# A change to a kernel

A Trainium2 kernel in Tile for eight cores. Each change is traced through the code before it is run; then its result is given, and at the end why.

## The inputs

From the reference program:

~~~python
D_MODEL = 2048
BATCH = 1
SEQ = 256
DEPTH = 2
N_MIXERS = 2
N_A_LAYERS = (DEPTH + 1) // 2
N_B_LAYERS = DEPTH // 2
DA_HEAD_DIM = 128
DA_HEADS = D_MODEL // (2 * DA_HEAD_DIM)
SW_HEAD_DIM = 64
SW_HEADS = D_MODEL // SW_HEAD_DIM
SW_KV_HEADS = SW_HEADS // 8
SW_GROUP = SW_HEADS // SW_KV_HEADS
SW_QKV_WIDTH = (SW_HEADS + 2 * SW_KV_HEADS) * SW_HEAD_DIM
WINDOW = 128
Q_BLOCK = 128
D_FF = 4 * D_MODEL
ROPE_THETA = 10000.0
LN_EPS = 1e-5
ALPHA = (2 * DEPTH) ** 0.25
BETA = (8 * DEPTH) ** -0.25
N_MOD = 6
kernel_name = "hybrid_diffattn_swa_sink_deepnorm_adaln"
_drawn_inputs = setup_float32
def setup_float32(seed: int = 0) -> dict:
    key = jax.random.key(0)
    ks = jax.random.split(key, 24)
    f32 = jnp.float32
    def nrm(k, shape, s):
        return jax.random.normal(k, shape, f32) * s
    D = D_MODEL
    return {
        "x": nrm(ks[0], (BATCH, SEQ, D), 1.0),
        "c": nrm(ks[1], (BATCH, D), 1.0),
        "w_ada": nrm(ks[2], (DEPTH, D, N_MOD * D), 0.2 * D ** -0.5),
        "b_ada": nrm(ks[3], (DEPTH, N_MOD * D), 0.02),
        "ln_mix_g": 1.0 + nrm(ks[4], (DEPTH, D), 0.02),
        "ln_mix_b": nrm(ks[5], (DEPTH, D), 0.02),
        "ln_mlp_g": 1.0 + nrm(ks[6], (DEPTH, D), 0.02),
        "ln_mlp_b": nrm(ks[7], (DEPTH, D), 0.02),
        "w_up": nrm(ks[8], (DEPTH, D, D_FF), D ** -0.5),
        "w_down": nrm(ks[9], (DEPTH, D_FF, D), BETA * D_FF ** -0.5),
        "a_w_qkv": nrm(ks[10], (N_A_LAYERS, D, 3 * D), D ** -0.5),
        "a_w_o": nrm(ks[11], (N_A_LAYERS, D, D), BETA * D ** -0.5),
        "a_lambda_q1": nrm(ks[12], (N_A_LAYERS, DA_HEAD_DIM), 0.1),
        "a_lambda_k1": nrm(ks[13], (N_A_LAYERS, DA_HEAD_DIM), 0.1),
        "a_lambda_q2": nrm(ks[14], (N_A_LAYERS, DA_HEAD_DIM), 0.1),
        "a_lambda_k2": nrm(ks[15], (N_A_LAYERS, DA_HEAD_DIM), 0.1),
        "a_subln_g": 1.0 + nrm(ks[16], (N_A_LAYERS, 2 * DA_HEAD_DIM), 0.02),
        "b_w_qkv": nrm(ks[17], (N_B_LAYERS, D, SW_QKV_WIDTH), D ** -0.5),
        "b_b_qkv": nrm(ks[18], (N_B_LAYERS, SW_QKV_WIDTH), 0.02),
        "b_sinks": nrm(ks[19], (N_B_LAYERS, SW_HEADS), 0.5),
        "b_w_o": nrm(ks[20], (N_B_LAYERS, D, D), BETA * D ** -0.5),
        "b_b_o": nrm(ks[21], (N_B_LAYERS, D), 0.02),
    }
def setup_float32(seed=0):
    import zlib
    import numpy as np
    out = dict(_drawn_inputs(seed))
    spreads = {}
    factors = {'a_lambda_q2': 3.091,
     'a_lambda_k2': 3.1,
     'a_subln_g': 22.42,
     'b_b_qkv': 7.227,
     'b_sinks': 8.0,
     'b_b_o': 3.819}
    for name, (base, spread) in spreads.items():
        noise = np.random.default_rng([zlib.crc32(name.encode()), seed]).standard_normal(out[name].shape)
        drawn = base * np.exp(spread * noise) if base else spread * noise
        out[name] = __import__('jax').numpy.asarray(drawn.astype(out[name].dtype))
    for name, factor in factors.items():
        out[name] = (out[name] * factor).astype(out[name].dtype)
    return out
def setup_inputs():
    return {k: jnp.asarray(v).astype(jnp.bfloat16) for k, v in setup_float32(0).items()}
~~~

## The kernel

This version passes the check below. Parts that the changes do not touch are left out, as marked.

~~~python
import math
import numpy as np
import ml_dtypes
from concourse import mybir, bass
F32 = mybir.dt.float32
BF = mybir.dt.bfloat16
ALU = mybir.AluOpType
ACT = mybir.ActivationFunctionType
AX = mybir.AxisListType.X
EPS = 1e-5
ALPHA = 4.0 ** 0.25
D = 2048
NEG = -1e30
GROUPS = [list(range(8))]
E8 = ("core_a", "core_b", "hbm")
def input_shard_spec():
    col3 = (None, None, E8)
    return {
        "w_up": col3,
        "w_down": (None, E8, None),
        "a_w_o": col3,
        "b_w_o": col3,
        "ln_mix_g": (None, E8),
        "ln_mix_b": (None, E8),
        "b_b_o": (None, E8),
        "b_sinks": (None, E8),
    }
def _tables():
    t = np.arange(256, dtype=np.float64)
    def rope(dim):
        inv = 1.0 / (10000.0 ** (np.arange(0, dim, 2, dtype=np.float64) / dim))
        ang = inv[:, None] * t[None, :]
        c, s = np.cos(ang), np.sin(ang)
        return np.concatenate([c, c], 0), np.concatenate([-s, s], 0)
    ca, sa = rope(128)
    cb, sb = rope(64)
    cb, sb = np.tile(cb, (2, 1)), np.tile(sb, (2, 1))
# ... lines 38 to 43 left out
    dup = np.zeros((128, 128))
    dup[i % 64, i] = 1
    duprot = np.zeros((128, 128))
# ... lines 47 to 53 left out
    return np.concatenate(
        [ident, perm_a, prev, causal, ca, sa, perm_b, dup, duprot, cb / 8, sb / 8, grp, sel], 1
    ).astype(ml_dtypes.bfloat16)
def kernel(tc, ins, outs):
# ... lines 58 to 61 left out
    NA, NB = 1024, 1920
    NSEM = 40
    SYNC = mybir.DependencyInfo(mybir.DependencyClass.Sync, mybir.DependencyReason.DATA)
    sp = nc.sync.partition_id()
    ap_ = nc.scalar.partition_id()
    with (
# ... lines 68 to 73 left out
        tc.psum_pool(name="mm", bufs=4) as pm,
        tc.psum_pool(name="ax", bufs=2) as px,
        tc.psum_pool(name="sc", bufs=2) as psc,
        tc.manual_schedule(engines={mybir.EngineType.PE, mybir.EngineType.Pool, mybir.EngineType.DVE, mybir.EngineType.Activation, mybir.EngineType.SP}),
    ):
        crow = cp.tile([16, 128], BF, name="crow")
        nc.scalar.dma_start(out=crow[:], in_=ins["c"][0].rearrange("(k p) -> k p", p=128))
        cst = cp.tile([128, NB], BF, name="cst")
        csu = cp.tile([128, 256], BF, name="csu")
        nc.scalar.dma_start(out=cst[:, 0:128], in_=table[:, 0:128])
        rowa = cp.tile([12, 256], BF, name="rowa")
        nc.scalar.dma_start(out=rowa[:], in_=ins["b_ada"][:, :].rearrange("l (s n) -> (l s) n", s=6)[:, bass.ds(ap_ * 256, 256)])
        nc.scalar.preload_act_table(ACT.Silu)
        xo = cp.tile([128, 2, 256], BF, name="xo")
        nc.sync.dma_start(out=xo[:], in_=x_in[0][:, bass.ds(sp * 256, 256)].rearrange("(h p) d -> p h d", p=128))
        rowb = cp.tile([8, 256], BF, name="rowb")
        rowc = cp.tile([6, 256], BF, name="rowc")
        nc.vector.memset(rowc[:], 0.0)
        row8 = cp.tile([8, 2, 256], BF, name="row8")
        sink = cp.tile([128, 4], BF, name="sink")
        bq = ins["b_b_qkv"][0]
        def small_loads_b():
            for n, nm in enumerate(("a_lambda_q1", "a_lambda_k1", "a_lambda_q2", "a_lambda_k2")):
                nc.gpsimd.dma_start(out=rowb[n // 2:1 + n // 2, 128 * (n % 2):128 * (n % 2) + 128], in_=ins[nm][:, :])
            nc.gpsimd.dma_start(out=rowb[2:3, :], in_=ins["a_subln_g"][:, :])
            for n, nm in enumerate(("ln_mix_g", "ln_mix_b")):
                nc.gpsimd.dma_start(out=rowb[3 + 2 * n:5 + 2 * n, :], in_=ins[nm][:, :])
            nc.gpsimd.dma_start(out=rowb[7:8, :], in_=ins["b_b_o"][:, :])
        def small_loads_c():
            gp = nc.gpsimd.partition_id()
            for n, nm in enumerate(("ln_mlp_g", "ln_mlp_b")):
                nc.gpsimd.dma_start(out=rowc[2 * n:2 + 2 * n, :], in_=ins[nm][:, bass.ds(gp * 256, 256)])
                nc.gpsimd.dma_start(out=row8[:, n, :], in_=ins[nm][1].rearrange("(c n) -> c n", c=8))
            nc.gpsimd.dma_start(out=rowc[4:5, :], in_=bq[bass.ds(gp * 256, 256)].unsqueeze(0))
            nc.gpsimd.dma_start(out=rowc[5:6, 0:64], in_=bq[bass.ds((gp // 2) * 64 + 2048, 64)].unsqueeze(0))
            nc.gpsimd.dma_start(out=rowc[5:6, 64:128], in_=bq[bass.ds((gp // 2) * 64 + 2304, 64)].unsqueeze(0))
            nc.gpsimd.dma_start(out=sink[:], in_=ins["b_sinks"][0].partition_broadcast(128))
        queue = []
        WINDOW = 5
        units = {}
        def throttled(i):
            if len(queue) >= WINDOW:
                tc.add_manual_dep(i.ins, queue[-WINDOW].ins.name, SYNC, reason="throttle")
            queue.append(i)
        W = {}
        def load(srcs, shape, key):
            t = wp.tile([128, 4096], BF, name="wt", tag="w")
            v = t[:].rearrange("p (a b) -> p a b", b=shape)
            part = 1024 // shape
            for a0 in range(4):
                for n, (s, c0, c1) in enumerate(srcs):
                    sl = slice(a0 * part, a0 * part + part)
                    i = nc.sync.dma_start(out=v[:, sl, c0:c1], in_=s[:, sl, :])
                    throttled(i)
                    if n == 0:
                        units[key + (a0,)] = i
            W[key] = v
        def kview(w):
            return w.rearrange("(k p) n -> p k n", p=128)
        def load_ada(l, s):
            v = kview(ins["w_ada"][l])
            load([(v[:, :, bass.ds(sp * 256 + 2048 * s, 256)], 0, 256)], 256, ("ada", l, s))
# ... lines 136 to 139 left out
        def load_mlp_up(l):
            v = kview(ins["w_up"][l])
            for n in range(4):
                load([(v[:, :, 256 * n:256 * n + 256], 0, 256)], 256, ("up", l, n))
        def load_mlp_down(l):
            v = kview(ins["w_down"][l])
            for n in range(4):
                load([(v[:, :, 512 * n:512 * n + 512], 0, 512)], 512, ("dn", l, n))
# ... lines 148 to 178 left out
        perm_b = cst[:, 1024:1152]
        dup = cst[:, 1152:1280]
        duprot = cst[:, 1280:1408]
        tCB, tSB = cst[:, 1408:1664], cst[:, 1664:1920]
        warm = cp.tile([128, 4], F32, name="warm")
        nc.vector.memset(warm[:], 0.0)
        ones = cp.tile([128, 128], BF, name="ones")
        nc.vector.memset(ones[:], 1.0)
        onesd = cp.tile([128, 2], BF, name="onesd")
        nc.vector.memset(onesd[:], 1.0 / D)
        epst = cp.tile([128, 1], F32, name="epst")
        nc.vector.memset(epst[:], EPS)
        pc = px.tile([128, 1024], BF, name="pc", tag="ax")
        nc.tensor.transpose(pc[:, 0:16], crow[:], ident[0:16, 0:16])
        cact = cp.tile([128, 16], BF, name="cact")
        nc.scalar.activation(cact[:], pc[:, 0:16], ACT.Silu)
        nc.scalar.preload_act_table_set("natural_log_exp_and_others")
        xT = cp.tile([128, 2, 2, 128], BF, name="xT")
        p = pm.tile([128, 2, 2, 128], BF, name="ptx", tag="mm")
# ... lines 198 to 201 left out
        pt = px.tile([128, 1024], BF, name="pt", tag="ax")
        for j in range(2):
            nc.tensor.transpose(pt[:, 12 * j:12 * j + 12], rowa[:, 128 * j:128 * j + 128], ident[0:12, 0:12])
        cola = cp.tile([128, 2, 12], F32, name="cola")
        nc.vector.tensor_copy(cola[:].rearrange("p a b -> p (a b)"), pt[:, 0:24])
        def ada_b(l, s):
            return cola[:, :, 6 * l + s]
        mod = {}
        def ada(l, s):
            ada_mm(l, s)()
        def ada_mm(l, s):
            w = W["ada", l, s]
            p = px.tile([128, 512], F32, name="pada", tag="ax")
            for j in range(2):
                for k in range(16):
                    nc.tensor.matmul(p[:, j:j + 1], w[:, k, 128 * j:128 * j + 128], cact[:, k:k + 1], start=(k == 0), stop=(k == 15))
            def finish():
                m = cp.tile([128, 2], F32, name=f"mod{l}{s}")
                if s in (1, 2, 4, 5):
                    nc.vector.scalar_tensor_tensor(m[:], p[:, 0:2], 1.0, ada_b(l, s), ALU.add, ALU.add)
                else:
                    nc.vector.tensor_tensor(m[:], p[:, 0:2], ada_b(l, s), ALU.add)
                mod[l, s] = m
            return finish
        HOLDS = [
            (("qkv0", 1, 0), ("h", 0, 1)),
# ... lines 228 to 236 left out
        def dest(shape, name, dt=BF):
            return cp.tile(shape, dt, name=name)
        shared = {}
        distinct = []
        for h in range(2):
            bo = dest([128, 8, 256], f"bo{h}")
            wd = 264 if h == 0 else 260
            bu = dest([128, 8, wd], f"bu{h}")
            br = dest([128, 8, 64], f"br{h}")
# ... lines 246 to 257 left out
        with tc.collective(replica_groups=GROUPS, shared_outs=[t[:] for t in distinct], sems=NSEM) as cc:
            sems = list(cc.sems)
            def send(key, src, **kw):
                d = shared[key]
                s = sems.pop()
                cc.remote_dma_broadcast_einops(d, src, remote_sem=s, **kw)
                cc.wait_inc(s, 16, acquire=[d])
            AG = dict(repeat="R p f -> S p R f")
            A2A = dict(rearrange="R p S f -> S p R f")
            send("warm", warm[:], **AG)
            small_loads_b()
            ev = {}
            ada(0, 1)
            ada(0, 0)
            for h in range(2):
                pay = payp.tile([128, 264], BF, name="payh", tag=f"pay{h}")
                for j in range(2):
                    ev["h", 0, h] = nc.vector.tensor_scalar(pay[:, 128 * j:128 * j + 128], xT[:, h, j, :], mod[0, 1][:, j:j + 1], mod[0, 0][:, j:j + 1], ALU.mult, ALU.add)
                send(("h", 0, h), pay[:, 0:256], **AG)
            load_rest()
            small_loads_c()
            def columns(rows, n, name):
                pt = px.tile([128, 1024], BF, name="pt" + name, tag="ax")
                for j in range(2):
                    nc.tensor.transpose(pt[:, n * j:n * j + n], rows[:, 128 * j:128 * j + 128], ident[0:n, 0:n])
                c = cp.tile([128, 2, n], F32, name="col" + name)
                nc.vector.tensor_copy(c[:].rearrange("p a b -> p (a b)"), pt[:, 0:2 * n])
                return c
            colb = columns(rowb, 8, "b")
            mix_g, mix_b = [[colb[:, :, 3 + 2 * n + l] for l in range(2)] for n in range(2)]
            bo_col = colb[:, :, 7]
            lam_init = 0.8 - 0.6 * math.exp(-0.3 * 0)
            lpf = cp.tile([128, 2], F32, name="lpf")
            onesf = cp.tile([128, 128], F32, name="onesf")
            nc.vector.memset(onesf[:], 1.0)
            nc.vector.tensor_tensor(lpf[:], colb[:, 0, 0:2], colb[:, 1, 0:2], ALU.mult)
            pl = px.tile([128, 512], F32, name="pl", tag="ax")
            nc.tensor.matmul(pl[:, 0:2], onesf[:], lpf[:], start=True, stop=True)
            lex = cp.tile([128, 2], F32, name="lex")
            nc.scalar.activation(lex[:], pl[:, 0:2], ACT.Exp)
            nlam = cp.tile([128, 1], F32, name="nlam")
            nc.vector.tensor_scalar(nlam[:], lex[:, 1:2], lex[:, 0:1], lam_init, ALU.subtract, ALU.subtract)
            gsub = cp.tile([128, 2], F32, name="gsub")
# ... lines 301 to 303 left out
            k0 = cp.tile([128, 2, 256], BF, name="k0")
            scale_a = 128 ** -0.5
            rot0 = {}
            def qkv0(h):
                d = shared["h", 0, h]
                for m in range(2):
                    qs = tp.tile([128, 2, 128], BF, name="qs", tag="qs", bufs=4)
                    p = pm.tile([128, 2, 128], F32, name="pqk", tag="mm")
                    for n in range(2):
                        for k in range(16):
                            nc.tensor.matmul(p[:, n, :], W["qkv0", m][:, k, 128 * n:128 * n + 128], d[:, k // 2, (k % 2) * 128:(k % 2) * 128 + 128], start=(k == 0), stop=(k == 15))
                    nc.scalar.activation(qs[:], p[:], ACT.Copy, scale=scale_a if m == 0 else 1.0)
                    rot0[h, m] = qs
                    yield
                pv = pm.tile([128, 512], F32, name="pv", tag="mm")
                for k in range(16):
                    nc.tensor.matmul(pv[:, 0:256], d[:, k // 2, (k % 2) * 128:(k % 2) * 128 + 128], W["qkv0", 2][:, k, :], start=(k == 0), stop=(k == 15))
                vt = cp.tile([128, 256], BF, name=f"vt{h}")
                nc.scalar.copy(vt[:], pv[:, 0:256])
                vtok[h] = vt
                yield
            def rope0(h, m):
                hs = slice(h * 128, h * 128 + 128)
                qs = rot0[h, m]
                pr = pm.tile([128, 2, 128], F32, name="prot", tag="mm")
                nc.tensor.matmul(pr[:], perm_a, qs[:], start=True, stop=True)
                t1 = tp.tile([128, 2, 128], BF, name="t1", tag=f"t1{m}")
                t2 = tp.tile([128, 2, 128], BF, name="t2", tag=f"t2{m}")
                nc.vector.tensor_tensor(t1[:], qs[:], tCA[:, hs].unsqueeze(1).to_broadcast([128, 2, 128]), ALU.mult)
                nc.vector.tensor_tensor(t2[:], pr[:], tSA[:, hs].unsqueeze(1).to_broadcast([128, 2, 128]), ALU.mult)
                if m == 0:
                    qk[h] = (t1, t2)
                else:
                    nc.vector.tensor_tensor(k0[:, :, hs], t1[:], t2[:], ALU.add)
            def attn0(h):
                nk = h + 1
                ks = slice(0, 128 * nk)
                s = psc.tile([128, 2, 256], F32, name="s", tag="s")
                for c in range(2):
                    for n in range(2):
                        nc.tensor.matmul(s[:, c, ks], qk[h][n][:, c, :], k0[:, c, ks], start=(n == 0), stop=False)
                    nc.tensor.matmul(s[:, c, h * 128:h * 128 + 128], ident, causal, start=False, stop=True)
                mx = tp.tile([128, 2], F32, name="mx")
                nc.vector.tensor_reduce(mx[:], s[:, 0:2, ks], AX, ALU.max, negate=True)
                e = tp.tile([128, 2, 256], BF, name="e", tag="e")
                sm = tp.tile([128, 2], F32, name="sm")
# ... lines 350 to 352 left out
                rc = tp.tile([128, 3], F32, name="rc")
                nc.vector.reciprocal(rc[:, 0:2], sm[:])
                nc.vector.tensor_scalar(rc[:, 2:3], rc[:, 1:2], nlam[:], None, ALU.mult)
                a = tp.tile([128, 256], BF, name="a")
                nc.vector.tensor_scalar(a[:, ks], e[:, 0, ks], rc[:, 0:1], None, ALU.mult)
                nc.vector.scalar_tensor_tensor(a[:, ks], e[:, 1, ks], rc[:, 2:3], a[:, ks], ALU.mult, ALU.add)
                pt_ = px.tile([128, 1024], BF, name="pat", tag="ax")
                for b in range(nk):
                    nc.tensor.transpose(pt_[:, b * 128:b * 128 + 128], a[:, b * 128:b * 128 + 128], ident)
                aT = tp.tile([128, 256], BF, name="aT")
                nc.vector.tensor_copy(aT[:, ks], pt_[:, ks])
                yield
                po = pm.tile([128, 512], F32, name="po", tag="mm")
                for b in range(nk):
                    nc.tensor.matmul(po[:, 0:256], aT[:, b * 128:b * 128 + 128], vtok[b][:], start=(b == 0), stop=(b == nk - 1))
                sq = tp.tile([128, 256], BF, name="sq")
                rs = tp.tile([128, 1], F32, name="rs")
                nc.scalar.activation(sq[:], po[:, 0:256], ACT.Square, scale=1.0 / 16.0, accum_out=rs[:])
                nc.scalar.activation(rs[:], rs[:], ACT.Ln, bias=epst[:])
                nc.scalar.activation(rs[:], rs[:], ACT.Exp, scale=-0.5)
                on = tp.tile([128, 256], BF, name="on")
                nc.scalar.activation(on[:], po[:, 0:256], ACT.Copy, scale=rs[:])
                yield
                pt_ = px.tile([128, 1024], BF, name="pot", tag="ax")
                o = tp.tile([128, 2, 128], BF, name="o")
                for j in range(2):
                    nc.tensor.transpose(pt_[:, j * 128:j * 128 + 128], on[:, j * 128:j * 128 + 128], ident)
                for j in range(2):
                    ev["o", 0, h] = nc.vector.tensor_scalar(o[:, j, :], pt_[:, j * 128:j * 128 + 128], gsub[:, j:j + 1], None, ALU.mult)
                send(("o", 0, h), o[:].rearrange("p a b -> p (a b)"), **AG)
                yield
            spare = []
            def heat(n):
                if not spare:
                    spare.append(psc.tile([128, 2, 256], F32, name="s", tag="s"))
                for _ in range(n):
                    nc.tensor.matmul(spare[0][:].rearrange("p a b -> p (a b)"), ident, cst[:, 512:1024], start=True, stop=True)
            k1 = cp.tile([128, 2, 256], BF, name="k1")
            ck = cp.tile([128, 2, 256], BF, name="ck")
            sk = cp.tile([128, 2, 256], BF, name="sk")
            ab_q = cp.tile([128, 3, 2], F32, name="abq")
            def zeros1():
                for h in range(2):
                    v1[h] = cp.tile([128, 2, 128], BF, name=f"vd{h}")
                    nc.gpsimd.memset(v1[h][:], 0.0)
                for t in (ck, sk):
                    nc.gpsimd.memset(t[:], 0.0)
            def tables1():
                for t, src in ((ck, tCB), (sk, tSB)):
                    nc.vector.tensor_scalar(t[0:64, 0, :], src[0:64], 8.0, None, ALU.mult)
                    nc.vector.tensor_scalar(t[64:128, 1, :], src[64:128], 8.0, None, ALU.mult)
            def qkv1(h):
                hs = slice(h * 128, h * 128 + 128)
                wd = 130 if h == 0 else 128
                d = shared["v", 0, h][:, :, 0:2 * wd].rearrange("p r (j t) -> p r j t", j=2)
                q1[h] = [None, None]
                def project(n):
                    p = pm.tile([128, 130], F32, name="pq1", tag="mm")
                    w = W["q1",] if n < 2 else W["kv1",]
                    c0 = 128 * n if n < 2 else 0
                    for k in range(16):
                        nc.tensor.matmul(p[:, 0:wd], w[:, k, c0:c0 + 128], d[:, k // 2, k % 2, 0:wd], start=(k == 0), stop=(k == 15))
                    return p
                def centre(n, p):
                    if h == 0:
                        nc.vector.tensor_tensor(ab_q[:, n, :], p[:, 128:130], abq_bias[:, n, :], ALU.add)
                    t = tp.tile([128, 128], F32, name=f"tq{n}", tag=("tup", "rup", "tq")[n])
                    nc.vector.scalar_tensor_tensor(t[:], st["v", 0, h][:, 0:128], ab_q[:, n, 0:1], p[:, 0:128], ALU.mult, ALU.subtract)
                    return t
                def normalize(n, t):
                    nc.vector.tensor_tensor(t[:], t[:], st["v", 0, h][:, 128:256], ALU.mult)
                    qs = tp.tile([128, 128], BF, name=f"qs1{n}")
                    nc.scalar.activation(qs[:], t[:], ACT.Identity, bias=ab_q[:, n, 1:2], scale=-1.0)
                    return qs
                def rope_q(n, qs):
                    pr = px.tile([128, 128], F32, name="prq", tag="ax")
                    nc.tensor.matmul(pr[:], perm_b, qs[:], start=True, stop=True)
                    t1 = tp.tile([128, 128], BF, name="t11", tag=f"t1{n}")
                    t2 = tp.tile([128, 128], BF, name="t21", tag=f"t2{n}")
                    nc.vector.tensor_tensor(t1[:], qs[:], tCB[:, hs], ALU.mult)
                    nc.vector.tensor_tensor(t2[:], pr[:], tSB[:, hs], ALU.mult)
                    q1[h][n] = (t1, t2)
                p2 = project(2)
                yield
                p0 = project(0)
                yield
                p1 = project(1)
                yield
                tk, t0 = centre(2, p2), centre(0, p0)
                kv = normalize(2, tk)
                qs0 = normalize(0, t0)
                yield
                pr = px.tile([128, 2, 128], F32, name="prk", tag="ax")
                nc.tensor.matmul(pr[:, 0, :], dup, kv[:], start=True, stop=True)
                nc.tensor.matmul(pr[:, 1, :], duprot, kv[:], start=True, stop=True)
                t3 = tp.tile([128, 2, 128], BF, name="t31")
                t4 = tp.tile([128, 2, 128], BF, name="t41")
                nc.vector.tensor_tensor(t3[:], pr[:, 0:1, :].to_broadcast([128, 2, 128]), ck[:, :, hs], ALU.mult)
                nc.vector.tensor_tensor(t4[:], pr[:, 1:2, :].to_broadcast([128, 2, 128]), sk[:, :, hs], ALU.mult)
                rope_q(0, qs0)
                nc.vector.tensor_tensor(k1[:, :, hs], t3[:], t4[:], ALU.add)
                yield
                qs1 = normalize(1, centre(1, p1))
                yield
                rope_q(1, qs1)
                pvt = px.tile([128, 1024], BF, name="pvt", tag="ax")
                nc.tensor.transpose(pvt[:, 0:128], kv[:], ident)
                yield
                for n in range(2):
                    nc.scalar.copy(v1[h][:, n, 64 * n:64 * n + 64], pvt[:, 64:128])
                yield
            def attn1(h):
                nk = h + 1
                ks = slice(0, 128 * nk)
                pairs = []
                for m in range(2):
                    s = spare.pop() if spare else psc.tile([128, 2, 256], F32, name="s", tag="s")
                    nm = tp.tile([128, 2], F32, name=f"nm{m}")
                    e = tp.tile([128, 2, 256], BF, name=f"e1{m}", tag=f"e{m}")
                    sm = tp.tile([128, 2], F32, name=f"sm{m}")
                    es = tp.tile([128, 2], F32, name=f"es{m}")
                    c = slice(2 * m, 2 * m + 2)
                    for n in range(2):
                        for i in range(2):
                            nc.tensor.matmul(s[:, n, ks], q1[h][m][i][:], k1[:, n, ks], start=(i == 0), stop=False)
                        nc.tensor.matmul(s[:, n, ks], ident, wmask if h else causal, start=False, stop=True)
                    nc.vector.tensor_reduce(nm[:], s[:, :, ks], AX, ALU.max, negate=True)
                    nc.vector.tensor_tensor(nm[:], nm[:], nsink[:, c], ALU.min)
                    nc.vector.tensor_tensor(es[:], nm[:], sinkf[:, c], ALU.add)
                    for n in range(2):
                        nc.scalar.activation(e[:, n, ks], s[:, n, ks], ACT.Exp, bias=nm[:, n:n + 1], accum_out=sm[:, n:n + 1])
                    nc.scalar.activation(es[:], es[:], ACT.Exp)
                    pairs.append((e, sm, es))
                    if m == 0:
                        yield
                yield
                pTs = []
                for m in range(2):
                    e, sm, es = pairs[m]
                    nc.vector.tensor_tensor(sm[:], sm[:], es[:], ALU.add)
                    nc.vector.reciprocal(sm[:], sm[:])
                    nc.vector.tensor_scalar(e[:, 0, ks], e[:, 0, ks], sm[:, 0:1], None, ALU.mult)
                    if m == 0:
                        nc.vector.tensor_scalar(e[:, 1, ks], e[:, 1, ks], sm[:, 1:2], None, ALU.mult)
                    else:
                        nc.scalar.activation(e[:, 1, ks], e[:, 1, ks], ACT.Copy, scale=sm[:, 1:2])
                for m in range(2):
                    e, sm, es = pairs[m]
                    pt_ = px.tile([128, 2, 2, 128], BF, name="pat1", tag="ax")
                    for n in range(2):
                        for b in range(nk):
                            nc.tensor.transpose(pt_[:, b, n, :], e[:, n, b * 128:b * 128 + 128], ident)
                    pT = tp.tile([128, 2, 2, 128], BF, name=f"pT{m}")
                    nc.scalar.copy(pT[:, 0:nk], pt_[:, 0:nk])
                    pTs.append(pT)
                    if m == 0:
                        yield
                yield
                o = tp.tile([128, 2, 128], BF, name="o")
                for m in range(2):
                    po = pm.tile([128, 128], F32, name="po1", tag="mm")
                    for n in range(2):
                        for b in range(nk):
                            nc.tensor.matmul(po[:], v1[b][:, n, :], pTs[m][:, b, n, :], start=(n == 0 and b == 0), stop=(n == 1 and b == nk - 1))
                    ev["o", 1, h] = nc.vector.tensor_copy(o[:, m, :], po[:])
                send(("o", 1, h), o[:].rearrange("p a b -> p (a b)"), **AG)
                yield
            def small(shape, name):
                return cp.tile(shape, F32, name=name)
            aff = {}
            def affine(kind, l, g, b, gate, ml, s_sc, s_sh):
                ab = cp.tile([128, 2, 2], BF, name=f"ab{kind}{l}")
                nc.vector.tensor_tensor(ab[:, :, 0], g, mod[ml, s_sc][:], ALU.mult)
                af = small([128, 2], f"af{kind}{l}")
                nc.vector.tensor_copy(af[:], ab[:, :, 0])
                ag = small([128, 2], f"ag{kind}{l}")
                nc.vector.tensor_tensor(ag[:], af[:], gate, ALU.mult)
                aff[kind, l] = (ab, af, ag, gate)
                for h in range(2):
                    ares(kind, l, h)
                def shift():
                    t = small([128, 2], f"abt{kind}{l}")
                    nc.vector.tensor_tensor(t[:], b, mod[ml, s_sc][:], ALU.mult)
                    nc.vector.tensor_tensor(ab[:, :, 1], t[:], mod[ml, s_sh][:], ALU.add)
                if (ml, s_sh) in mod:
                    shift()
                return shift
            ar = {}
            def ares(kind, l, h):
                if (kind, l) not in aff or (kind, l, h) not in res or (kind, l, h) in ar:
                    return
                t = zp.tile([128, 2, 128], F32, name="ares")
                for j in range(2):
                    nc.scalar.activation(t[:, j, :], res[kind, l, h][:, j, :], ACT.Copy, scale=aff[kind, l][1][:, j:j + 1])
                ar[kind, l, h] = t
            def push(kind, l, h, y):
                ab, af, ag, gate = aff[kind, l]
                wd = 130 if h == 0 else 128
                whole = payp.tile([128, 264], BF, name="pay", tag=f"pay{h}")[:, 0:2 * wd + 4]
                pay = whole[:, 0:2 * wd].rearrange("p (a b) -> p a b", a=2)
                zt = zp.tile([128, 2, 128], BF, name="z")
                zz = tp.tile([128, 2, 128], BF, name="zz")
                for j in range(2):
                    nc.vector.scalar_tensor_tensor(zt[:, j, :], y[:, j, 0:128], gate[:, j:j + 1], res[kind, l, h][:, j, :], ALU.mult, ALU.add)
                nc.scalar.activation(zz[:], zt[:], ACT.Square)
                for j in range(2):
                    nc.vector.scalar_tensor_tensor(pay[:, j, 0:128], y[:, j, 0:128], ag[:, j:j + 1], ar[kind, l, h][:, j, :], ALU.mult, ALU.add)
                z[kind, l, h] = zt
                yield
                if h == 0:
                    nc.vector.tensor_copy(pay[:, :, 128:130], ab[:])
                ps = px.tile([128, 512], F32, name="pst", tag="ax")
# ... lines 565 to 568 left out
                nc.vector.tensor_copy(hi, ps[:, 0:2])
                ev[kind, l, h] = nc.vector.tensor_tensor(whole[:, 2 * wd + 2:2 * wd + 4], ps[:, 0:2], hi, ALU.subtract)
                send((kind, l, h), whole, **AG)
                yield
            def rstd_of(mean, name):
                nv = tp.tile([128, 1], F32, name="nv" + name)
                nc.vector.tensor_scalar(nv[:], mean[:, 0:1], mean[:, 0:1], mean[:, 1:2], ALU.mult, ALU.subtract)
                rs = tp.tile([128, 1], F32, name="rs" + name)
                nc.scalar.activation(rs[:], nv[:], ACT.Ln, bias=epst[:], scale=-1.0)
                nc.scalar.activation(rs[:], rs[:], ACT.Exp, scale=-0.5)
                return rs
            def stats(kind, l, h):
                d = shared["s" + kind, l, h]
                ss = tp.tile([128, 2], F32, name="ss")
                nc.vector.tensor_reduce(ss[:], d.rearrange("p r (a f) -> p f r a", a=2), mybir.AxisListType.XY, ALU.add)
                rs = rstd_of(ss, "t")
                dg = tp.tile([128, 3, 128], BF, name="dg")
                nc.vector.tensor_scalar(dg[:, 0, :], ident, ss[:, 0:1], None, ALU.mult)
                yield
                nc.vector.tensor_scalar(dg[:, 1, :], ident, rs[:], None, ALU.mult)
                nc.vector.scalar_tensor_tensor(dg[:, 2, :], ident, rs[:], dg[:, 1, :], ALU.mult, ALU.subtract)
                yield
                ps = px.tile([128, 512], F32, name="pst2", tag="ax")
                nc.tensor.matmul(ps[:, 0:256], ones[:], dg[:, 0:2, :], start=True, stop=False)
                nc.tensor.matmul(ps[:, 128:256], ones[:], dg[:, 2, :], start=False, stop=True)
                t = zp.tile([128, 256], F32, name="st")
                nc.scalar.copy(t[:], ps[:, 0:256])
                st[kind, l, h] = t
                yield
            def residual(kind, l, h, nkey, ga, ba):
                s_ = st[kind, l, h]
                t = tp.tile([128, 2, 128], F32, name="rt", tag="rt")
                r = rp.tile([128, 2, 128], F32, name="res", tag="res")
                nc.vector.tensor_tensor(t[:], z[kind, l, h][:], s_[:, 0:128].unsqueeze(1).to_broadcast([128, 2, 128]), ALU.subtract)
                nc.vector.tensor_tensor(t[:], t[:], s_[:, 128:256].unsqueeze(1).to_broadcast([128, 2, 128]), ALU.mult)
                for j in range(2):
                    nc.scalar.activation(r[:, j, :], t[:, j, :], ACT.Identity, bias=ba[:, j:j + 1], scale=ga[:, j:j + 1])
                res[nkey + (h,)] = r
                ares(*nkey, h)
            def scaled(tag, src, m, add=None):
                r = small([128, 2], f"scl{tag}")
                if add is None:
                    nc.vector.tensor_scalar(r[:], src, m, None, ALU.mult)
                else:
                    nc.vector.scalar_tensor_tensor(r[:], src, m, add, ALU.mult, ALU.add)
                return r
            def wo(l, h):
                d = shared["o", l, h].rearrange("p r (j t) -> p r j t", j=2)
                p = pm.tile([128, 2, 256], F32, name="pwo", tag="mm")
                for j in range(2):
                    for k in range(16):
                        nc.tensor.matmul(p[:, j, 0:128], W["wo", l][:, k, j * 128:j * 128 + 128], d[:, k // 2, k % 2, :], start=(k == 0), stop=(k == 15))
                    yield
                yield from push("u", l, h, p)
            def up(l, h, lag=1):
                wd = 130 if h == 0 else 128
                d = shared["u", l, h][:, :, 0:2 * wd].rearrange("p r (j t) -> p r j t", j=2)
                if h == 0:
                    hid[l] = cp.tile([128, 8, 256], BF, name="hid")
                    ab_up[l] = small([128, 8, 2], f"abup{l}")
                s_ = t = None
                def finish(n, t):
                    nc.vector.tensor_tensor(t[:], t[:], s_[:, 128:256], ALU.mult)
                    r = tp.tile([128, 128], F32, name="rup")
                    nc.scalar.activation(r[:], t[:], ACT.Relu, bias=ab_up[l][:, n, 1:2], scale=-1.0)
                    nc.scalar.activation(hid[l][:, n, h * 128:h * 128 + 128], r[:], ACT.Square)
                ps, ts = {}, {}
                def evac(n):
                    if h == 0:
                        nc.vector.tensor_copy(ab_up[l][:, n, :], ps[n][:, 128:130])
                    if n:
                        finish(n - 1, ts[n - 1])
                    ts[n] = tp.tile([128, 128], F32, name="tup")
                    nc.vector.scalar_tensor_tensor(ts[n][:], s_[:, 0:128], ab_up[l][:, n, 0:1], ps[n][:, 0:128], ALU.mult, ALU.subtract)
                    if n == 7:
                        finish(7, ts[7])
                for n in range(8):
                    w = W["up", l, n // 2]
                    c0 = (n % 2) * 128
                    ps[n] = p = pm.tile([128, 512], F32, name="pup", tag="mm")
                    for k in range(16):
                        nc.tensor.matmul(p[:, 0:wd], w[:, k, c0:c0 + 128], d[:, k // 2, k % 2, 0:wd], start=(k == 0), stop=(k == 15))
                    if n > lag - 1:
                        s_ = st["u", l, h]
                        for m in range(lag + 1) if n == lag else (n,):
                            evac(m)
                    yield
            def down0(h):
                src = cp.tile([128, 8, 256], BF, name=f"dsrc{h}")
                for g in range(4):
                    w = W["dn", 0, g]
                    for f in range(4):
                        if f % 2 == 0:
                            p = pm.tile([128, 2, 128], F32, name="pdn", tag="mm")
                        for k in range(8):
                            nc.tensor.matmul(p[:, f % 2, :], w[:, k, f * 128:f * 128 + 128], hid[0][:, k, h * 128:h * 128 + 128], start=(k == 0), stop=(k == 7))
                        if f % 2:
                            dst = src[:, 2 * g + f // 2, :]
                            s_ = p[:].rearrange("p a b -> p (a b)")
                            if f // 2:
                                ev["r", 0, h] = nc.vector.tensor_copy(dst, s_)
                            else:
                                nc.scalar.copy(dst, s_)
                            if (g, f) == (3, 3):
                                send(("r", 0, h), src[:], **A2A)
                            yield
            def fold0(h):
                d = shared["r", 0, h]
                p = pm.tile([128, 2, 128], F32, name="pfold", tag="mm")
                for r in range(8):
                    nc.tensor.matmul(p[:].rearrange("p a b -> p (a b)"), ident, d[:, r, :], start=(r == 0), stop=(r == 7))
                yield
                yield from push("v", 0, h, p)
            def resend(h):
                r = res["t", 1, h]
                src = cp.tile([128, 8, 2, 2, 16], BF, name=f"rsrc{h}")
                for j in range(2):
                    v = r[:, j, :].rearrange("p (s t) -> p s t", s=8)
                    nc.vector.tensor_copy(src[:, :, 0, j, :], v)
                    nc.vector.tensor_tensor(src[:, :, 1, j, :], v, src[:, :, 0, j, :], ALU.subtract)
                send(("res", 1, h), src[:].rearrange("p s a j t -> p s (a j t)"), **A2A)
            def down1(h):
                whole = cp.tile([128, 2, 8, 16, 8], BF, name=f"dsrc{h}")
                order = [(q // 2, q % 2) if h == 0 else (q % 8, q // 8) for q in range(16)]
                ps = {}
                def evac(q):
                    c, half = order[q]
                    dst = whole[:, half, :, :, c]
                    s_ = ps[q][:].rearrange("p (s t) -> p s t", s=8)
                    gt = xgate[:, c, half:half + 1]
                    if q % 2:
                        nc.vector.tensor_scalar(dst, s_, gt, None, ALU.mult)
                    else:
                        nc.scalar.activation(dst, s_, ACT.Copy, scale=gt)
                    if c == 7:
                        send(("r", 2, h, half), whole[:, half].rearrange("p s t c -> p s (t c)"), **A2A)
                for q in range(16):
# ... lines 706 to 709 left out
                    ps[q] = p = pm.tile([128, 128], F32, name="pdl", tag="mm")
# ... lines 711 to 714 left out
                    if h == 0:
# ... lines 716 to 718 left out
                        if q == 15:
                            evac(14)
                            evac(15)
                    else:
                        evac(q - 1)
                        evac(q)
                    yield
            grow = cp.tile([128, 2, 256], F32, name="grow")
            def rows1():
                pr = pm.tile([128, 512], F32, name="prow", tag="mm")
                nc.tensor.matmul(pr[:], sel8, row8[:].rearrange("p a b -> p (a b)"), start=True, stop=True)
                nc.scalar.copy(grow[:].rearrange("p a b -> p (a b)"), pr[:])
                nc.vector.tensor_copy(grpf[:], csu[:, 0:128])
            sel8 = csu[0:8, 128:256]
            grpf = small([128, 128], "grpf")
            def tail(h):
                dr = shared["res", 1, h].rearrange("p c (a j t) -> p a j t c", a=2, j=2)
                rst = tp.tile([128, 2, 2, 128], BF, name="rst")
                nc.vector.tensor_copy(rst[:].rearrange("p a j (t c) -> p (a j) t c", c=8), dr.rearrange("p a j t c -> p (a j) t c"))
                ps, sps = [], []
                for j in range(2):
                    d = shared["r", 2, h, j]
                    p = pm.tile([128, 128], F32, name="pfl", tag="mm")
# ... lines 742 to 745 left out
                    sp_ = tp.tile([128, 2], F32, name=f"sfp{j}")
                    junk = tp.tile([128, 128], BF, name="junk")
                    nc.scalar.activation(junk[:], p[:], ACT.Square, accum_out=sp_[:, 1:2])
                    nc.vector.tensor_reduce(sp_[:, 0:1], p[:], AX, ALU.add)
                    ps.append(p)
                    sps.append(sp_)
                    yield
                pg = px.tile([128, 512], F32, name="pg", tag="ax")
                for j in range(2):
                    nc.tensor.matmul(pg[:, 0:2], grpf[:], sps[j][:], start=(j == 0), stop=(j == 1))
                mean = tp.tile([128, 2], F32, name="meanf")
                nc.vector.tensor_copy(mean[:], pg[:, 0:2])
                rs = rstd_of(mean, "f")
                t = tp.tile([128, 2, 128], F32, name="tf")
                fo = tp.tile([128, 256], BF, name="fo")
                for j in range(2):
                    nc.vector.scalar_tensor_tensor(t[:, j, :], ps[j][:], mean[:, 0:1], grow[:, 0, 128 * j:128 * j + 128], ALU.subtract, ALU.mult)
                nc.vector.scalar_tensor_tensor(fo[:], t[:].rearrange("p a b -> p (a b)"), rs[:], grow[:, 1, :], ALU.mult, ALU.add)
                send(("f", 1, h), fo[:], **AG)
                nc.sync.dma_start(out=out[0][h * 128:h * 128 + 128, :].flatten().rearrange("(r p n) -> p r n", r=8, n=256), in_=shared["f", 1, h])
                yield
            def go(g, n=99):
                for _ in range(n):
                    if next(g, g) is g:
                        break
            qa, qb, aa, ab_ = qkv0(0), qkv0(1), attn0(0), attn0(1)
            go(qa, 1)
            go(qb, 1)
            go(qa, 1)
            rope0(0, 0)
            rope0(0, 1)
            go(qb, 1)
            go(qa)
            go(aa, 1)
            rope0(1, 0)
            go(qb)
            go(aa, 1)
            rope0(1, 1)
            go(aa, 1)
            go(ab_, 1)
            go(aa)
            ada(0, 2)
            go(ab_, 1)
            go(ab_, 1)
            for h in range(2):
                res["u", 0, h] = rp.tile([128, 2, 128], F32, name="res", tag="res")
                nc.vector.tensor_scalar(res["u", 0, h][:], xT[:, h], ALPHA, None, ALU.mult)
            ada(0, 4)
            go(ab_)
            ada(0, 3)
            affine("u", 0, mix_g[0], mix_b[0], mod[0, 2], 0, 4, 3)
            wa, wb = wo(0, 0), wo(0, 1)
            go(wa, 3)
            go(wa)
            go(wb)
            colc = columns(rowc, 6, "c")
            mlp_g, mlp_b = [[colc[:, :, 2 * n + l] for l in range(2)] for n in range(2)]
            abq_bias = cp.tile([128, 3, 2], F32, name="abqb")
# ... lines 804 to 806 left out
            nsink = cp.tile([128, 4], F32, name="nsink")
            nc.vector.tensor_scalar(nsink[:], sink[:], -1.0, None, ALU.mult)
            sinkf = cp.tile([128, 4], F32, name="sinkf")
            nc.vector.tensor_copy(sinkf[:], sink[:])
            ga0 = scaled("a", mix_g[0], ALPHA)
            ba0 = scaled("b", mix_b[0], ALPHA)
            ua, ub = up(0, 0), up(0, 1)
            sa, sb = stats("u", 0, 0), stats("u", 0, 1)
            go(ua, 1)
            go(sa)
            go(ua, 5)
            go(sb, 2)
            go(ua)
            go(ub, 1)
            go(sb)
            go(ub, 2)
            residual("u", 0, 0, ("v", 0), ga0, ba0)
            go(ub, 3)
            da, db = down0(0), down0(1)
            zeros1()
            go(da, 4)
            go(ub)
            tables1()
            go(da)
            ada(0, 5)
            go(db, 2)
            ada(1, 1)
            shift0 = affine("v", 0, mlp_g[0], mlp_b[0], mod[0, 5], 1, 1, 0)
            fa, fb = fold0(0), fold0(1)
            go(fa, 2)
            ada(1, 0)
            shift0()
            go(fa)
            go(db, 1)
            residual("u", 0, 1, ("v", 0), ga0, ba0)
            go(db, 1)
            qa, qb = qkv1(0), qkv1(1)
            aa, ab_ = attn1(0), attn1(1)
            sa, sb = stats("v", 0, 0), stats("v", 0, 1)
            go(sa, 2)
            go(qa, 2)
            go(sa)
            go(qa, 2)
            go(db, 2)
            go(qa, 1)
            go(db, 1)
            go(qa, 1)
            go(aa, 1)
            go(qa, 1)
            go(aa, 1)
            go(db)
            go(qa)
            mod12 = ada_mm(1, 2)
            go(aa)
            wa, wb = wo(1, 0), wo(1, 1)
            mod14 = ada_mm(1, 4)
            mod12()
            ga1 = scaled("a1", mlp_g[0], ALPHA)
            gb = small([128, 2], "gbo")
            nc.vector.tensor_tensor(gb[:], mod[1, 2][:], bo_col, ALU.mult)
            ba1 = scaled("b1", mlp_b[0], ALPHA, gb[:])
            residual("v", 0, 0, ("u", 1), ga1, ba1)
            go(fb, 1)
            mod14()
            shift1 = affine("u", 1, mix_g[1], mix_b[1], mod[1, 2], 1, 4, 3)
            go(fb)
            go(wa, 2)
            mod13 = ada_mm(1, 3)
            go(wa, 1)
            mod13()
            shift1()
            go(wa)
            go(qb, 2)
            go(sb, 2)
            go(qb, 1)
            go(sb)
            go(qb, 3)
            go(ab_, 1)
            go(qb)
            ua, ub = up(1, 0), up(1, 1)
            sa, sb = stats("u", 1, 0), stats("u", 1, 1)
            heat(4)
            go(ab_, 1)
            go(ua, 1)
            go(sa, 2)
            heat(6)
            go(ab_, 1)
            go(sa)
            go(ua, 1)
            go(ab_, 1)
            go(ua, 2)
            go(ab_)
            residual("v", 0, 1, ("u", 1), ga1, ba1)
            ga2 = scaled("a2", mix_g[1], ALPHA)
            ba2 = scaled("b2", mix_b[1], ALPHA)
            go(ua, 3)
            heat(3)
            go(wb, 3)
            go(ua, 1)
            go(wb)
            ada(1, 5)
            send("gate", mod[1, 5][:], **AG)
            rows1()
            da, db = down1(0), down1(1)
            ta, tb = tail(0), tail(1)
            residual("u", 1, 0, ("t", 1), ga2, ba2)
            resend(0)
            go(da, 1)
            go(sb, 2)
            go(ub, 1)
            go(sb)
            go(ub)
            go(da, 3)
            residual("u", 1, 1, ("t", 1), ga2, ba2)
            resend(1)
            go(da)
            go(db, 2)
            go(ta, 1)
            go(db, 1)
            go(ta, 1)
            go(db, 1)
            go(ta, 1)
            go(db, 2)
            go(tb, 1)
            go(db)
            go(ta)
            go(tb)
            for unit, event in HOLDS:
                tc.add_manual_dep(units[unit].ins, ev[event].ins.name, SYNC, reason="hold")
~~~

## The check

Each version is built for the chip and then run in the instruction-level simulator with its race detector on. The run must end, and the outputs must be finite and agree with the reference within bounds. A version can fail by a data race, a semaphore race, a deadlock, NaN or inf, wrong values, a read of memory that it has not written, or a refusal by the build. The simulator fills memory that was never written with NaN and refuses most reads of bytes that still belong to an earlier tile. Tile gives a tile its slot at its first write; tiles of one tag take their slots in the order in which the code first writes them, while other ready work may be reordered; a deadlock over slots is found when the kernel is built.

## Change 1, to the kernel above

~~~diff
--- before.py
+++ after.py
@@ -432,26 +432,44 @@
                     nc.vector.tensor_tensor(t1[:], qs[:], tCB[:, hs], ALU.mult)
                     nc.vector.tensor_tensor(t2[:], pr[:], tSB[:, hs], ALU.mult)
                     q1[h][n] = (t1, t2)
+                def rope_k(kv):
+                    pr = px.tile([128, 2, 128], F32, name="prk", tag="ax")
+                    nc.tensor.matmul(pr[:, 0, :], dup, kv[:], start=True, stop=True)
+                    nc.tensor.matmul(pr[:, 1, :], duprot, kv[:], start=True, stop=True)
+                    t3 = tp.tile([128, 2, 128], BF, name="t31")
+                    t4 = tp.tile([128, 2, 128], BF, name="t41")
+                    nc.vector.tensor_tensor(t3[:], pr[:, 0:1, :].to_broadcast([128, 2, 128]), ck[:, :, hs], ALU.mult)
+                    nc.vector.tensor_tensor(t4[:], pr[:, 1:2, :].to_broadcast([128, 2, 128]), sk[:, :, hs], ALU.mult)
+                    return t3, t4
+                def add_k(t3, t4):
+                    nc.vector.tensor_tensor(k1[:, :, hs], t3[:], t4[:], ALU.add)
                 p2 = project(2)
                 yield
-                p0 = project(0)
-                yield
-                p1 = project(1)
-                yield
-                tk, t0 = centre(2, p2), centre(0, p0)
-                kv = normalize(2, tk)
-                qs0 = normalize(0, t0)
-                yield
-                pr = px.tile([128, 2, 128], F32, name="prk", tag="ax")
-                nc.tensor.matmul(pr[:, 0, :], dup, kv[:], start=True, stop=True)
-                nc.tensor.matmul(pr[:, 1, :], duprot, kv[:], start=True, stop=True)
-                t3 = tp.tile([128, 2, 128], BF, name="t31")
-                t4 = tp.tile([128, 2, 128], BF, name="t41")
-                nc.vector.tensor_tensor(t3[:], pr[:, 0:1, :].to_broadcast([128, 2, 128]), ck[:, :, hs], ALU.mult)
-                nc.vector.tensor_tensor(t4[:], pr[:, 1:2, :].to_broadcast([128, 2, 128]), sk[:, :, hs], ALU.mult)
-                rope_q(0, qs0)
-                nc.vector.tensor_tensor(k1[:, :, hs], t3[:], t4[:], ALU.add)
-                yield
+                if h == 0:
+                    kv = normalize(2, centre(2, p2))
+                    yield
+                    add_k(*rope_k(kv))
+                    yield
+                    p0 = project(0)
+                    yield
+                    p1 = project(1)
+                    yield
+                    qs0 = normalize(0, centre(0, p0))
+                    rope_q(0, qs0)
+                    yield
+                else:
+                    p0 = project(0)
+                    yield
+                    p1 = project(1)
+                    yield
+                    tk, t0 = centre(2, p2), centre(0, p0)
+                    kv = normalize(2, tk)
+                    qs0 = normalize(0, t0)
+                    yield
+                    tt = rope_k(kv)
+                    rope_q(0, qs0)
+                    add_k(*tt)
+                    yield
                 qs1 = normalize(1, centre(1, p1))
                 yield
                 rope_q(1, qs1)
@@ -514,7 +532,7 @@
                     for n in range(2):
                         for b in range(nk):
                             nc.tensor.matmul(po[:], v1[b][:, n, :], pTs[m][:, b, n, :], start=(n == 0 and b == 0), stop=(n == 1 and b == nk - 1))
-                    ev["o", 1, h] = nc.vector.tensor_copy(o[:, m, :], po[:])
+                    ev["o", 1, h] = nc.scalar.copy(o[:, m, :], po[:])
                 send(("o", 1, h), o[:].rearrange("p a b -> p (a b)"), **AG)
                 yield
             def small(shape, name):
@@ -839,71 +857,74 @@
             go(fa)
             go(db, 1)
             residual("u", 0, 1, ("v", 0), ga0, ba0)
-            go(db, 1)
+            go(db, 2)
             qa, qb = qkv1(0), qkv1(1)
             aa, ab_ = attn1(0), attn1(1)
             sa, sb = stats("v", 0, 0), stats("v", 0, 1)
             go(sa, 2)
-            go(qa, 2)
-            go(sa)
-            go(qa, 2)
-            go(db, 2)
             go(qa, 1)
             go(db, 1)
+            go(sa)
+            go(qa, 1)
+            go(db, 1)
+            go(qa, 1)
+            go(qa, 2)
+            go(db)
+            go(qa, 1)
             go(qa, 1)
             go(aa, 1)
             go(qa, 1)
             go(aa, 1)
-            go(db)
             go(qa)
             mod12 = ada_mm(1, 2)
             go(aa)
             wa, wb = wo(1, 0), wo(1, 1)
+            go(fb, 1)
+            go(fb, 1)
             mod14 = ada_mm(1, 4)
+            go(fb)
             mod12()
             ga1 = scaled("a1", mlp_g[0], ALPHA)
             gb = small([128, 2], "gbo")
             nc.vector.tensor_tensor(gb[:], mod[1, 2][:], bo_col, ALU.mult)
             ba1 = scaled("b1", mlp_b[0], ALPHA, gb[:])
             residual("v", 0, 0, ("u", 1), ga1, ba1)
-            go(fb, 1)
             mod14()
             shift1 = affine("u", 1, mix_g[1], mix_b[1], mod[1, 2], 1, 4, 3)
-            go(fb)
+            heat(3)
             go(wa, 2)
             mod13 = ada_mm(1, 3)
             go(wa, 1)
             mod13()
             shift1()
             go(wa)
+            go(qb, 3)
+            go(sb, 2)
+            go(sb)
             go(qb, 2)
-            go(sb, 2)
-            go(qb, 1)
-            go(sb)
-            go(qb, 3)
-            go(ab_, 1)
-            go(qb)
             ua, ub = up(1, 0), up(1, 1)
             sa, sb = stats("u", 1, 0), stats("u", 1, 1)
-            heat(4)
+            go(ua, 1)
+            go(sa, 2)
+            go(ab_, 1)
+            go(qb, 1)
+            go(sa)
+            go(ua, 1)
+            go(qb)
             go(ab_, 1)
             go(ua, 1)
-            go(sa, 2)
-            heat(6)
             go(ab_, 1)
-            go(sa)
             go(ua, 1)
-            go(ab_, 1)
-            go(ua, 2)
             go(ab_)
             residual("v", 0, 1, ("u", 1), ga1, ba1)
             ga2 = scaled("a2", mix_g[1], ALPHA)
             ba2 = scaled("b2", mix_b[1], ALPHA)
             go(ua, 3)
+            heat(1)
+            go(wb, 3)
             heat(3)
-            go(wb, 3)
+            go(wb)
             go(ua, 1)
-            go(wb)
             ada(1, 5)
             send("gate", mod[1, 5][:], **AG)
             rows1()
~~~

### Trace

1. The hunks, in order.
   - `qkv1`: the key rotation moves into `rope_k` and `add_k` (`prk` in px tag "ax", `t31`, `t41`, `k1`). For h == 0 the order becomes p2, kv, k1, p0, p1, qs0 with q rope; h == 1 keeps the old order.
   - `attn1`: the output copy from `po1` (pm, "mm") to `o` moves from `nc.vector.tensor_copy` to `nc.scalar.copy`, which is also the event `ev["o", 1, h]`.
   - Driver, first half: `db`, `qa`, `sa` are re-interleaved; `fb` is advanced before `ada_mm(1, 4)` and finished before `mod12()`; `heat(3)` is added.
   - Driver, second half: `qb`, `sb`, `ua`, `sa`, `ab_` are re-interleaved; `heat(4)` and `heat(6)` go; `heat(1)` comes in and the heats sit elsewhere around `wb`.

2. Does the new `qkv1(0)` read `st["v", 0, 0]` before it exists? `stats` yields after `dg[:, 0]`, after `dg[:, 2]`, and after `st[kind, l, h] = t`. The driver runs `go(sa, 2)`, `go(qa, 1)` (p2 only), `go(db, 1)`, `go(sa)`. The second `go(qa, 1)` is the first to call `centre`, so the entry has been set.

3. Yields of `qkv1(0)` are now nine: p2, kv, k1, p0, p1, qs0, qs1, rope 1 with `pvt`, and v1. The calls give 1, 1, 1, 2, 1, 1, so seven stages are done when `go(aa, 1)` starts the m = 0 scores. These read `q1[0][0]` (stage 6) and `k1[:, n, 0:128]` (stage 3). Stage 8 then sets `q1[0][1]` before the m = 1 scores, and `go(qa)` writes `v1[0]` before `po1`. `ck` and `sk` were filled by `zeros1` and `tables1` earlier. Every name is bound and written ahead of its read.

4. `down0(1)` has 8 yields, two for each g. The calls are 2, 1, 2, 1, 1, then `go(db)`: seven done, and the last reaches (3, 3) and its send of `("r", 0, 1)`. `fold0(1)` reads that only afterwards, at the first `go(fb, 1)`.

5. Is the moved `o` copy legal? ScalarE reads PSUM and writes SBUF bf16, and the m = 1 copy still comes last for the send. Both `po1` and `o` are tracked tiles, so the engine change carries its own waits. The event name is still bound; the `HOLDS` entries are left out in part and are not guessed at.

6. Does `heat(3)` spoil score tiles? It appends one "s" tile to `spare`. `attn1(1)` pops it for m = 0, and m = 1 takes a fresh tile. `heat(1)` later makes another, shared by the following `heat(3)`. Each tile is one bank: 2 × 256 fp32 is 2 KiB. The scores' `start=(i == 0)` overwrites the heated data, and group n = 0 is complete before n = 1 starts. That closes.

7. The two-slot tag "ax" in the first half. `px` is declared `bufs=2`. `ada_mm` writes `p = px.tile([128, 512], F32, name="pada", tag="ax")` on TensorE, and only the returned `finish` reads it, on VectorE. The tile lives until `finish` has run.
   - `mod12 = ada_mm(1, 2)` takes slot A.
   - `go(aa)` writes `pat1` for m = 0 in slot B; `nc.scalar.copy(pT...)` frees it, and m = 1 uses B again. Two tiles at most are live.
   - The first `go(fb, 1)` runs the fold into pm. The second enters `push` and stops at its first yield: `zt`, `zz`, `pay`, with no "ax" tile.
   - `mod14 = ada_mm(1, 4)` takes slot B. Both slots are now live, and both readers are still to come.
   - `go(fb)` resumes `push` after that yield and makes `ps = px.tile([128, 512], F32, name="pst", tag="ax")`, a third tile.
   - Only then does `mod12()` appear, and `mod14()` later still.

8. Can the third tile get a slot anyway? Slot A is released by the `mod[1, 2]` operation in `finish` (s = 2, so `scalar_tensor_tensor`) on VectorE; B by `mod[1, 4]`, further down. The `pst` write is among the left-out lines, but `nc.vector.tensor_copy(hi, ps[:, 0:2])` reads the tile, so some write precedes it, and that write is where the slot is needed.

9. May VectorE run `finish` first? `tc.manual_schedule` names PE, Pool, DVE, Activation and SP, so the written order is the order of each queue; the Trainium skill's PSUM page says that VectorE's queue is strict FIFO. On VectorE the written order is `tensor_copy(hi, ...)`, the `subtract`, then `mod12()`. The cycle is:
   - the first write of `pst` waits for a release of A or B;
   - A waits for the `mod12` finish, B for the `mod14` finish;
   - both finishes stand behind `tensor_copy(hi, ...)` on VectorE;
   - that copy waits for the write of `pst`.

   No edge depends on timing. In the earlier order, `mod12()` followed `mod14` directly, and `mod14()` came before the `go(fb)` that reached `pst`, so at most two tiles were live. The move of `go(fb)` between `ada_mm(1, 4)` and `mod12()` makes three.

10. Could an earlier "ax" user leave more room? PSUM has 8 banks, and the pools take 4 + 2 + 2, so no bank lies outside them for a third "ax" tile. Tag "s" has its own two slots and cannot lend one.

11. The second half, briefly. `go(qb, 3)` makes p2, p0, p1; `sb` finishes before `go(qb, 2)` centres p2 and p0, so `st["v", 0, 1]` exists. `ua` gets 1 + 1 + 1 + 1 + 3 + 1 = 8 trips, and `go(sa)` precedes its second trip, where `lag` = 1 first reads `st["u", 1, 0]`. `q1[1][1]` and `v1[1]` are written by `go(qb)` before the second `go(ab_, 1)`. In pm, p1 of `qb` and one `pup` tile overlap, well under four. No name or count fails there.

12. Weighing: the regrouped `qkv1` and the ScalarE copy hold. The three live tiles in a two-slot tag form a cycle on every schedule that keeps the written order, which the manual schedule asks for. It is met while slots are assigned, before any value can be wrong. The only doubt is whether the builder would move a ready `finish` ahead on VectorE. The forecast is a deadlock over the "ax" slots, found when the kernel is built.

Verdict before the run: it deadlocks (chance of passing: 7 in 100).

### Result

The version deadlocked.

~~~text
concourse.bass_interp.DeadlockException: Deadlock detected!
Tile pst_2141 (needed by I-2142, InstMatmult from kernel.py::585) is waiting for a slot of tag 'ax' of pool 'ax' (bufs=2); all of that tag's slots are held by pada_2029, pada_2108.
If the tiles on a line above must be live at the same time, raise bufs= for their tag or give some of them another tag.
Core 0, ins I-407, InstDMACopy from kernel.py::126 deadlocked waiting for instruction I-2265, InstTensorTensor from kernel.py::588 to complete in instruction I-407
Core 0, ins I-408, InstDMACopy from kernel.py::126 deadlocked waiting for instruction I-407, InstDMACopy from kernel.py::126 to start in instruction I-408
Core 0, ins I-409, InstDMACopy from kernel.py::126 deadlocked waiting for instruction I-408, InstDMACopy from kernel.py::126 to start in instruction I-409
Core 0, ins I-414, InstDMACopy from kernel.py::126 deadlocked waiting for instruction I-413, InstDMACopy from concourse/ker
~~~

## Trying a fix

Step 9 found this cycle: pst_2141, needed by I-2142, waits for "ax" (bufs=2), held by pada_2029 and pada_2108, from `ada_mm(1, 2)` and `ada_mm(1, 4)`. The moved `go(fb)` needs one reader ahead; `mod12()` is already next. The message is cut.

~~~diff
--- before.py
+++ after.py
@@ -883,6 +883,6 @@
             go(fb, 1)
             mod14 = ada_mm(1, 4)
+            mod12()
             go(fb)
-            mod12()
             ga1 = scaled("a1", mlp_g[0], ALPHA)
             gb = small([128, 2], "gbo")
~~~

With `mod12()` ahead of the copy to `hi`, its slot is released and `pst` has a place beside the second `pada`; two tiles are live. `mod14()` still follows, and no name is read early. The later `ada_mm(1, 3)` is finished before the next `pst`. What remains is a second fault hidden by the build error: the left-out `HOLDS` entries and pool sizes met in the new order, or the ScalarE event. That risk looks small. Chance of passing: 86 in 100.

The patched version passed the check.

The run confirms that calling `mod12()`, which reads the first `pada` tile and writes `mod[1, 2]`, before `go(fb)` is enough for the "ax" slots, and it shows no second fault; the patched version was not run on a chip. The patch cures the fault and keeps every hunk. It gives up only having the `mod12` read on VectorE behind the second half of `push`. Any place for `mod12()` between `ada_mm(1, 2)` and `go(fb)` would serve the same slot count. No hunk was tested alone.

## Why change 1 failed

A tile holds its slot until its last reader has run, and an engine whose order is fixed reaches that reader only after everything written before it. The slot count comes from the pool's declaration and the message, the fixed order from `tc.manual_schedule`, which lists DVE. Before the change, both `finish` calls stood ahead of the `go(fb)` that asks for `pst`; one of them there is enough, as the patch shows, and the change left neither.

On a chip. The build stops while the instructions are being ordered, so no program exists and nothing reaches a chip.

The trace in hindsight. Steps 7 to 9 decided it. The result settles the doubt left in step 12: the builder did not move a ready `finish` ahead. Step 8 rested on the left-out matmul that writes `pst`; the message confirms that an InstMatmult needs the tile. The patched version shows that the rest of the change, which step 11 and the first half of step 12 held sound, passes the check once one reader stands before `go(fb)`.

To carry over. When a driver of generators is reordered around a split producer and `finish`, count the live tiles of each tag between the two halves and compare with `bufs`, including tiles that a resumed generator takes.
